# A change to a kernel

A Trainium2 kernel in raw Bass. Each change is traced through the code before it is run; then its result is given, and at the end why.

## The inputs

From the reference program:

~~~python
D_MODEL = 1024
BATCH = 1
SEQ = 1024
DEPTH = 1
GRID_W = 64
CTX_LEN = 256
HY_WIDTH = 512
HY_ORDER = 2
HY_COLS = (HY_ORDER + 1) * HY_WIDTH
S5_WIDTH = 512
S5_GROUP = 16
S5_GROUPS = S5_WIDTH // S5_GROUP
S5_STATE = 64
MIX_WIDTH = HY_WIDTH + S5_WIDTH
IN_COLS = HY_COLS + S5_WIDTH
SHORT_CONV = 3
POS_EMB_DIM = 33
FILTER_WIDTH = 64
FILTER_OUT = HY_ORDER * 2 * HY_WIDTH
DECAY_FAST = 0.3
DECAY_SLOW = 1.5
DECAY_TARGET = 1e-2
N_EXPERTS = 16
EXPERT_FF = 2816
CAPACITY_FACTOR = 2
N_MOD = 6
NORM_EPS = 1e-6
kernel_name = "hybrid_hyena_s5_ec_dit_block"
~~~

The reference program's inputs, by name, type and shape:

~~~text
x: float32 [1, 1024, 1024]
c: float32 [1, 1024]
ctx: float32 [1, 256, 1024]
c_ctx: float32 [1024]
mod_w: float32 [1, 1024, 6144]
mod_b: float32 [1, 6144]
norm1_g: float32 [1, 1024]
norm2_g: float32 [1, 1024]
w_in: float32 [1, 1024, 2048]
w_out: float32 [1, 1024, 1024]
conv_w: float32 [1, 3, 1536]
conv_b: float32 [1, 1536]
hy_w1: float32 [1, 33, 64]
hy_b1: float32 [1, 64]
hy_freq: float32 [1, 2, 64]
hy_w2: float32 [1, 64, 64]
hy_b2: float32 [1, 64]
hy_w3: float32 [1, 64, 2048]
hy_b3: float32 [1, 2048]
hy_bias: float32 [1, 2, 512]
s5_lam_re: float32 [1, 2, 32, 64]
s5_lam_im: float32 [1, 2, 32, 64]
s5_log_step: float32 [1, 2, 32]
s5_b_re: float32 [1, 2, 32, 64, 16]
s5_b_im: float32 [1, 2, 32, 64, 16]
s5_c_re: float32 [1, 2, 32, 16, 64]
s5_c_im: float32 [1, 2, 32, 16, 64]
s5_d: float32 [1, 512]
s5_glu_w: float32 [1, 512, 512]
s5_glu_b: float32 [1, 512]
router_w: float32 [1, 1024, 16]
ex_w_gate: float32 [1, 16, 1024, 2816]
ex_w_up: float32 [1, 16, 1024, 2816]
ex_w_down: float32 [1, 16, 2816, 1024]
final_g: float32 [1024]
~~~

## The kernel

This version passes the check below. Parts that the changes do not touch are left out, as marked.

~~~python
import math
from contextlib import ExitStack
import concourse.bass as bass
import numpy as np
from concourse import mybir
F32 = mybir.dt.float32
F32R = mybir.dt.float32r
I32 = mybir.dt.int32
U32 = mybir.dt.uint32
ALU = mybir.AluOpType
ACT = mybir.ActivationFunctionType
AX = mybir.AxisListType
P = 128
# ... lines 14 to 19 left out
HY = 512
# ... lines 21 to 67 left out
    tt = np.linspace(0.0, 1.0, SEQ, dtype=np.float32)[t].astype(np.float64)
# ... lines 69 to 78 left out
class Links:
    def __init__(self, eng, sem):
        self.eng, self.sem, self.n = eng, sem, 0
    def __call__(self, ins):
        self.n += 1
        ins.then_inc(self.sem, 1)
        self.eng.wait_ge(self.sem, self.n)
def bcast(ap, shape):
    return ap.unsqueeze(len(shape) - 1).to_broadcast(shape)
class Core:
    def __init__(self, nc, ctx, ins, consts, out):
        self.nc, self.ctx, self.i, self.c, self.out = nc, ctx, ins, consts, out
        self.base = -(-nc.sbuf_base // 32) * 32
        self.arena = ctx.enter_context(nc.sbuf_tensor("arena", [P, 206 * 256], F32))
        self.ps = ctx.enter_context(nc.psum_tensor("psum", [P, 8, 512], F32))
        a = self.arena
        kb = 256
        def at(first, n, start=0):
            return a[:, int((start + first) * kb):int((start + first) * kb) + int(n * kb)]
        self.at = at
# ... lines 99 to 109 left out
        self.ident = small[:, 128:256]
# ... lines 111 to 129 left out
        self.x1_d, self.x2_d = dram("scratch_x1", P, 8, HY), dram("scratch_x2", P, HQ, SEQ)
# ... lines 131 to 137 left out
        self.tables_in, self.local_put = kept("k_tables_in"), kept("k_local")
        self.tokens_got = [kept(f"k_x{s}") for s in range(5)]
        self.first_weights = kept("k_w0")
# ... lines 141 to 147 stand in the diff
    def end_stage(self):
        if self.stage_sems:
            self.nc.clear_and_free_semaphores(self.stage_sems)
            self.nc.all_engine_barrier()
        self.stage_sems = []
def prepare(k):
    nc, ps = k.nc, k.ps
# ... lines 155 to 157 left out
    tt, ts, stt = nc.vector.tensor_tensor, nc.vector.tensor_scalar, nc.vector.scalar_tensor_tensor
    sd = k.greg.rearrange("p (w j c) -> p w j c", w=2, j=8)
# ... lines 160 to 163 left out
    hid0, hid1 = (k.at(56 + 4 * i, 4)[0:FW, :] for i in range(2))
    feats = k.at(64, 4)[0:FEATS, :]
    half = k.at(64, 4).rearrange("p (w c) -> p w c", w=2)
# ... lines 167 to 176 stand in the diff
    silu_c = k.at(136, 1).rearrange("p (k m) -> p k m", k=KD)
    sel = k.at(137, 1)[:, 0:P]
    acc = k.at(138, 2)
# ... lines 180 to 200 left out
    cneg = par[:, 512:1024].rearrange("p (c h) -> p c h", c=NC)
    wmod = k.i["mod_w"].rearrange("l (k p) n -> p (l k) n", p=P)
    loaded, ready, turned, silu, colsd, hload, hmm, hready, sine, sload, rload, spread, sturned, bturned, brawd, ctd, bbd = (
# ... lines 204 to 209 stand in the diff
        k.sem("s_" + n) for n in ("aready", "adone", "cneg", "ot", "ep", "bd", "tr", "lmm", "ev", "put_out"))
    put_in, put_lw, sput = k.tables_in, k.local_put, k.spec_put
    xin = k.at(100, 8).rearrange("p (s n) -> p s n", s=2)
    xgot = [k.sem(f"a_x{i}") for i in range(2)]
    ss, mean, root = (k.sem("a_" + n) for n in ("ss", "mean", "root"))
    dmm, cp, done = (k.sem("d_" + n) for n in ("mm", "cp", "done"))
    wgot = [k.sem(f"a_w{s}") for s in range(NSLOT)]
    biasin = [k.sem(f"a_bias{s}") for s in range(2)]
    dgot = [k.sem(f"d_got{s}") for s in range(2)]
    row_banks = (6, 0)
    def table(eng, link, out, q, d, cre, cim, first, sign, s0, s1):
        cols = slice(d * PAIRS + QA * q, d * PAIRS + QA * q + QA)
        e = slice(first[d], first[d] + T)
# ... lines 223 to 231 left out
        eng.tensor_tensor(o[0], o[0], m0, ALU.subtract)
# ... lines 233 to 235 left out
    with nc.Block() as block:
        @block.sync
        def _(sp):
# ... lines 239 to 241 left out
            def unit(u):
                c4, kk = divmod(u, 8)
                if u >= NSLOT:
                    sp.wait_ge(used, u - NSLOT + 1)
                sp.dma_start(wbuf[:, u % NSLOT], wmod[:, kk, c4 * 2 * D:(c4 + 1) * 2 * D]).then_inc(wgot[u % NSLOT], 16)
            def bias(c4):
                if c4 == 1:
                    sp.wait_ge(ready, 9)
                else:
                    sp.wait_ge(tr, 1)
                for g in range(4):
                    n = c4 * 2 * D + g * 512
                    sp.dma_start(mod_rows[32 * g:32 * g + 1, c4 % 2, :], k.i["mod_b"][0:1, n:n + 512]).then_inc(biasin[c4 % 2], 16)
            def row_out(c4):
                sp.wait_ge(ev, c4 + 1)
                for g in range(4):
                    r, h = divmod(4 * (c4 - 1) + g, 2)
                    sp.dma_start(k.mod_d[r:r + 1, h * 512:h * 512 + 512], mod_rows[32 * g:32 * g + 1, c4 % 2, :]).then_inc(rowput, 16)
            def dft(h):
                if h >= 2:
                    sp.wait_ge(dmm, 3 * (h - 2) + 3)
                sp.dma_start(ring[:, h % 2, 0:1536], k.c["dft_filter"][h % 4].rearrange("p m k n -> p (m k n)")).then_inc(dgot[h % 2], 16)
# ... lines 264 to 268 left out
            def hyb(order):
                sp.wait_ge(kmm, 8 * order + 8)
# ... lines 271 to 281 left out
            sp.dma_start(k.ident, k.c["identity"]).then_inc(loaded, 16)
# ... lines 283 to 286 left out
            unit(0)
# ... lines 288 to 290 left out
            for r, name in enumerate(("s5_b_re", "s5_b_im")):
                sp.dma_start(raw[32 * r:32 * r + 32, :], k.i[name][0].rearrange("d (a w) p h -> (d a) (w p h)", w=2)).then_inc(rload, 16)
            for r, name in enumerate(("s5_c_re", "s5_c_im")):
                sp.dma_start(raw[64 + 32 * r:96 + 32 * r, :], k.i[name][0].rearrange("d (a w) h p -> (d a) (w h p)", w=2)).then_inc(rload, 16)
# ... lines 295 to 316 stand in the diff
            unit(18)
            row_out(1)
            dft(4)
            unit(19)
# ... lines 321 to 326 stand in the diff
            row_out(2)
# ... lines 328 to 333 stand in the diff
            c = FIRST_CHUNK
            sp.dma_start(k.w_in_first, k.i["w_in"].rearrange("l (k p) n -> p (l k) n", p=P)[:, :, c * P:(c + 1) * P]).then_inc(k.first_weights, 16)
# ... lines 336 to 339 left out
        def _(pool):
# ... lines 341 to 343 left out
            nc.gpsimd.memset(hid2[FW:FW + 1, :], 1.0).then_inc(ready, 1)
# ... lines 345 to 361 left out
                pool.wait_ge(otd, q + 1)
                pool.dma_start(k.s5_out[q], ot.rearrange("p r d a n -> p (r d a n)")).then_inc(put_out, 16)
# ... lines 364 to 370 stand in the diff
            for q in range(4):
                tables(q)
            pool.wait_ge(put_out, 64)
        @block.tensor
        def _(pe):
            def unit(u):
                c4, kk = divmod(u, 8)
                pe.wait_ge(wgot[u % NSLOT], 16 * (u // NSLOT + 1))
                if kk == 0 and c4:
                    pe.wait_ge(ev, c4)
                for g in range(4):
                    last = nc.tensor.matmul(ps[32 * g:32 * g + 32, 4, :], silu_c[:, kk, :], wbuf[:, u % NSLOT, g * 512:(g + 1) * 512], start=kk == 0, stop=kk == KD - 1)
                last.then_inc(used, 1)
            def kernel_rows(order, j):
                n = 8 * order + j
# ... lines 386 to 400 stand in the diff
                pe.wait_ge(accd, order + 1)
                pe.wait_ge(kf, 8 * order + 8)
                last = nc.tensor.matmul(ps[:, 6, :], sel, acc, start=True, stop=True)
                if order:
                    for q in range(HQ):
                        last = nc.tensor.matmul(ps[:, 7, q:q + 1], acc[:, q * P:(q + 1) * P], sel[:, 0:1], start=True, stop=True)
                last.then_inc(amm, 1)
            def step(i):
# ... lines 409 to 413 left out
                seq = sd[:, 0 if s >= 3 else 1]
# ... lines 415 to 421 left out
            def quarter(q):
                pe.wait_ge(afree, q // 2 + 1)
                pe.wait_ge(epd, q + 1)
                for i in range(4):
# ... lines 426 to 428 left out
                    for a in range(QA):
                        last = nc.tensor.transpose(ps[:, 6 + i % 2, a * P:(a + 1) * P], ep[:, r, d, a, :], k.ident)
# ... lines 431 to 439 left out
                for i, (r, d) in enumerate(((0, 0), (1, 0), (0, 1), (1, 1))):
# ... lines 441 to 448 left out
            nc.tensor.transpose(ps[:, 0, 0:NROWS], rows, k.ident[0:NROWS, 0:NROWS]).then_inc(turned, 1)
# ... lines 450 to 455 left out
            unit(0)
            pe.wait_ge(sine, 1)
            for h in range(2):
                last = nc.tensor.matmul(ps[0:FW, 6 + h, :], w2, hid2[0:FW, h * 512:(h + 1) * 512], start=True, stop=True)
            last.then_inc(hmm, 1)
            pe.wait_ge(spread, 1)
            nc.tensor.transpose(ps[:, 1, 0:96], srows, k.ident[0:96, 0:96]).then_inc(sturned, 1)
            pe.wait_ge(rload, 64)
            for h in range(NH):
                last = nc.tensor.transpose(ps[:, 2 + h // 8, (h % 8) * 64:(h % 8) * 64 + 64], raw[0:64, :].rearrange("p (n h) -> p h n", h=NH)[:, h, :], k.ident[0:64, 0:64])
            pe.wait_ge(colsd, 2)
            for h in range(NH):
                for w in range(2):
                    last = nc.tensor.matmul(ps[NP * w:NP * w + NP, h // 8, (h % 8) * 64:(h % 8) * 64 + 64],
# ... lines 470 to 476 stand in the diff
                kernel_rows(0, j)
# ... lines 478 to 509 stand in the diff
                    row_sums(1, j - 3)
                    row_sums(1, j - 2)
# ... lines 512 to 517 stand in the diff
            step(13)
            column_sums(1)
            step(14)
# ... lines 521 to 528 left out
        def _(act):
            act.dma_start(w1, k.i["hy_w1"][0]).then_inc(hload, 16)
            act.dma_start(feats, k.c["feats_t"]).then_inc(hload, 16)
            for i, src in enumerate((k.i["hy_b1"], k.i["hy_b2"], k.i["hy_freq"][0, 0:1], k.i["hy_freq"][0, 1:2])):
# ... lines 533 to 537 left out
            def sine_of(layer):
                act.wait_ge(hready, layer + 1)
                nc.scalar.activation(hid2[0:FW, :], hid1, ACT.Sin, scale=TURN).then_inc(sine, 1)
            def absolute(order, j):
                n = 8 * order + j
                act.wait_ge(kf, n + 1)
                if j == 0:
                    act.wait_ge(edge, order + 1)
                if n >= 3:
                    act.wait_ge(summed, n - 2)
                nc.scalar.activation(ab[j % 3], sd[:, :, j, :], ACT.Abs).then_inc(absd, 1)
            def total(order):
                act.wait_ge(summed, 8 * order + 8)
                nc.scalar.activation(acc, ps[:, 5, :], ACT.Copy).then_inc(accd, 1)
# ... lines 552 to 563 left out
            def half_of(i):
# ... lines 565 to 567 left out
                nc.scalar.activation(half[:, (i // 3) % 2, :], ps[:, 1, :], ACT.Copy).then_inc(cp, 1)
            def quarter(q):
                for i in range(4):
# ... lines 571 to 574 left out
                    nc.scalar.activation(et[:, r, d], ps[:, 6 + i % 2, :].rearrange("p (a n) -> p a n", a=QA), ACT.Copy).then_inc(sev, 1)
                act.wait_ge(sev, 5 * q + 4)
                act.dma_start(k.s5_in[q], et.rearrange("p r d a n -> p (r d a n)")).then_inc(put_in, 16)
                act.wait_ge(lmm, q + 1)
                if q:
                    act.wait_ge(put_lw, 16 * q)
# ... lines 581 to 588 stand in the diff
            nc.scalar.activation(dt, lt[:, 64:96], ACT.Exp).then_inc(adone, 1)
            for j in range(8):
                absolute(0, j)
                if j == 2:
                    act.wait_ge(aready, 2)
                    nc.scalar.activation(sc[0], sc[0], ACT.Exp).then_inc(adone, 1)
                if j == 4:
# ... lines 596 to 606 stand in the diff
            half_of(9)
            quarter(1)
            for j in range(8):
# ... lines 610 to 628 left out
        def _(dve):
            link = Links(dve, own)
            def hidden(layer):
                dve.wait_ge(hmm, layer + 1)
                z = ps[0:FW, 6:8, :].rearrange("p b n -> p (b n)")
                link(ts(hid0, z, vec[:, layer:layer + 1], vec[:, 4 + layer:5 + layer], ALU.add, ALU.mult))
                link(ts(hid1, hid0, ROUND, ROUND, ALU.add, ALU.subtract))
                tt(hid1, hid0, hid1, ALU.subtract).then_inc(hready, 1)
            def kernel_rows(order, j):
                n = 8 * order + j
                dve.wait_ge(kmm, n + 1)
                b = row_banks[j % 2]
                tt(sd[:, 0, j, :], ps[:, b, :], decay[:, j, :], ALU.mult)
# ... lines 642 to 649 stand in the diff
            def add_bias_tap(order):
                dve.wait_ge(amm, order + 1)
                dve.wait_ge(hybin, 16 * (order + 1))
                dve.wait_ge(kf, 8 * order + 8)
                link(tt(tapped, tap, ps[0:1, 6, :], ALU.mult))
                tt(sd[0:1, 0, 0, :], sd[0:1, 0, 0, :], tapped, ALU.add).then_inc(sdr, 1)
# ... lines 656 to 659 left out
            def mod_row(c4):
                dve.wait_ge(used, 8 * c4 + 8)
                dve.wait_ge(biasin[c4 % 2], 64)
                r = mod_rows[:, c4 % 2, :]
                tt(r, ps[:, 4, :], r, ALU.add).then_inc(ev, 1)
            def even(i):
# ... lines 666 to 669 left out
                tt(even_m[h % 2], ps[:, 0, :], half[:, h % 2, :], ALU.subtract).then_inc(done, 1)
                dve.wait_ge(done, i + 1)
            def odd(i):
# ... lines 673 to 677 left out
                if s == 1:
                    tt(o[:, 1, :], b, even_p[0], ALU.add)
                    tt(o[:, 3, :], b, even_p[0], ALU.subtract).then_inc(done, 1)
                elif s == 2:
                    tt(o[:, 1, :], b, even_m[0], ALU.subtract)
                    tt(o[:, 3, :], b, even_m[0], ALU.add).then_inc(done, 1)
                elif s == 4:
                    tt(o[:, 0, :], even_p[1], b, ALU.add)
                    tt(o[:, 2, :], even_p[1], b, ALU.subtract).then_inc(done, 1)
                else:
                    tt(o[:, 0, :], even_m[1], b, ALU.add)
                    tt(o[:, 2, :], even_m[1], b, ALU.subtract).then_inc(done, 1)
# ... lines 690 to 696 left out
            def diagonals(q):
# ... lines 698 to 701 left out
                for w in range(2):
                    p = slice(NP * w, NP * w + NP)
# ... lines 704 to 716 left out
            def steps1():
                for s in (sc[1], sc[2]):
                    link(ts(pre, s, ROUND, ROUND, ALU.add, ALU.subtract))
                    link(tt(s, s, pre, ALU.subtract))
                ts(w0, tau, float(T), None, ALU.mult).then_inc(aready, 1)
                dve.wait_ge(aready, 3)
                link(ts(w1s, w0, ROUND, ROUND, ALU.add, ALU.subtract))
                tt(k.tau8, w0, w1s, ALU.subtract)
                ts(cneg, ct[:, 1], -1.0, None, ALU.mult)
# ... lines 726 to 730 left out
            def factors():
                lr, li = lt[:, 0:32], lt[:, 32:64]
                link(ts(w0, pre[:, :, 1], -1.0, None, ALU.add))
# ... lines 734 to 739 left out
                link(tt(q1, q1, w1s, ALU.subtract))
# ... lines 741 to 746 left out
            def scaled_inputs():
# ... lines 748 to 753 left out
                tt(bbar[:, 0], bbar[:, 0], sb[0], ALU.subtract)
                link(tt(bbar[:, 1], bbar[:, 1], sb[1], ALU.add))
                nc.vector.tensor_copy(w0[:, 0:1], w1s[:, 0:1]).then_inc(bbd, 1)
            def modulation_columns():
                dve.wait_ge(tr, 1)
                r = ROWS["mod_b"][0]
                z = ps[:, 3, :].rearrange("p (b g r) -> p g b r", b=4, g=4)[:, :, :, 0:2]
                link(tt(k.mod_cols.rearrange("p (g b) w -> p g b w", g=4), z, bcast(k.cols[:, r:r + 16].rearrange("p (g b) -> p g b", g=4), [P, 4, 4, 2]), ALU.add))
                r = ROWS["norm1"][0]
                for w in range(2):
                    last = nc.vector.scalar_tensor_tensor(k.scale1[:, w, :], k.mod_cols[:, 8:16, w], 1.0, k.cols[:, r:r + 8], ALU.add, ALU.mult)
                last.then_inc(colsd, 1)
            nc.vector.memset(w3[FW:P, :], 0.0).then_inc(zeroed, 1)
            nc.vector.memset(hid2[FW:P, :], 0.0).then_inc(zeroed, 1)
            dve.wait_ge(turned, 1)
            dve.wait_ge(silu, 1)
            nc.vector.tensor_copy(k.cols, ps[:, 0, 0:NROWS]).then_inc(colsd, 1)
            dve.wait_ge(hload, 16 * 7)
            link(ts(vec[:, 4:6], vec[:, 2:4], INV_TURN, None, ALU.mult))
            hidden(0)
# ... lines 774 to 783 stand in the diff
                last = nc.vector.tensor_copy(ct[:, r], craw[:, r])
            last.then_inc(ctd, 1)
            dve.wait_ge(kload, 16)
            extras = {1: steps0, 3: steps1, 6: steps2}
            for j in range(8):
# ... lines 789 to 791 left out
                if j == 1:
                    dve.wait_ge(ctd, 1)
# ... lines 794 to 800 stand in the diff
            add_bias_tap(0)
            odd(1)
            odd(2)
            states_table(0, 0)
            even(3)
# ... lines 806 to 811 stand in the diff
            odd(7)
            odd(8)
# ... lines 814 to 818 left out
            odd(11)
            for j in range(8):
# ... lines 821 to 826 stand in the diff
            even(12)
            add_bias_tap(1)
            odd(13)
# ... lines 830 to 846 left out
            ts(r, r, 1.0 / D, EPS, ALU.mult, ALU.add).then_inc(mean, 1)
            dve.wait_ge(root, 1)
            nc.vector.reciprocal(r, r)
def mix(k):
    nc, ps = k.nc, k.ps
# ... lines 852 to 857 left out
    last_unit = [max(i for i, (x, _) in enumerate(units) if x == n) for n in range(NCT)]
    ends = {i: n for n, i in enumerate(last_unit)}
# ... lines 860 to 869 left out
    h = [k.over(f"p_h{i}", at, 4, F32).rearrange("p (k t) -> p k t", k=KD) for i, at in enumerate((152, 156, 25))]
    x_high, x_low = (k.over(f"p_x{n}", 48 + 32 * i, 32).rearrange("p (k t) -> p k t", k=KD) for i, n in enumerate(("high", "low")))
    c_high, c_low = (k.over(f"p_c{n}", 176 + 8 * i, 8).rearrange("p (k t) -> p k t", k=KD) for i, n in enumerate(("high", "low")))
    wraw = [k.w_in_first] + [k.over(f"p_wraw{s}", 128 + 4 * s, 4, F32).rearrange("p (k n) -> p k n", k=KD) for s in range(1, NW)]
    wlow = [k.over(f"p_wlow{s}", 128 + 4 * s, 4).rearrange("p (k n) -> p k n", k=KD) for s in range(NW)]
    whigh = [k.over(f"p_whigh{s}", 140 + 4 * s, 4).rearrange("p (k n) -> p k n", k=KD) for s in range(NW)]
# ... lines 876 to 891 left out
    wgot = [k.first_weights] + [k.sem(f"p_w{s}") for s in range(1, NW)]
    uout = [k.sem(f"p_uout{s}") for s in range(3)]
    x1o, x2o = ([k.sem(f"p_{n}out{q}") for q in range(HQ)] for n in ("x1", "x2"))
    norm, tr, ev, hhi, hlo = (k.sem("p_" + n) for n in ("norm", "tr", "ev", "hhi", "hlo"))
    mm, mid, conv, own, whi, wlo, vtr, vev, pre = (k.sem("p_" + n) for n in ("mm", "mid", "conv", "own", "whi", "wlo", "vtr", "vev", "pre"))
    tgot, ogot = k.sem("q_in"), k.sem("q_out")
    ugot = [k.sem(f"q_u{b}") for b in range(3)]
    yput = [k.sem(f"q_put{b}") for b in range(2)]
    smm, sev, angs, angc, sins, omm, oev, scand, std = (k.sem("q_" + n) for n in ("smm", "sev", "angs", "angc", "sins", "omm", "oev", "scan", "std"))
# ... lines 901 to 906 left out
    with nc.Block() as block:
# ... lines 908 to 1000 left out
        def _(pe):
            def turn_tokens(n):
                pe.wait_ge(norm, n + 1)
                if n >= 2:
                    pe.wait_ge(ev, n - 1)
                for kk in range(KD):
                    last = nc.tensor.transpose(ps[:, 4 + 2 * (n % 2) + kk // 4, (kk % 4) * P:(kk % 4 + 1) * P], xn[:, n % 2, kk * P:(kk + 1) * P], k.ident)
                last.then_inc(tr, 1)
# ... lines 1009 to 1031 left out
            def states(q):
                pe.wait_ge(tgot, 16 * (q + 1))
                pe.wait_ge(ugot[q % 3], 16 * T * (q // 3 + 1))
                if q == 0:
                    pe.wait_ge(ev, NT)
# ... lines 1037 to 1092 left out
        def _(act):
            def scaled(n):
                act.wait_ge(got[n % NX], 16 * (n // NX + 1))
                if n >= 2:
                    act.wait_ge(tr, n - 1)
                nc.scalar.activation(xn[:, n % 2, :], xin[n % NX], ACT.Copy, scale=k.rstd[:, n:n + 1]).then_inc(norm, 1)
            def high_tile(n):
                act.wait_ge(ev, n + 1)
                high = c_high if n < 2 else x_high
                nc.scalar.activation(high[:, :, columns_of(n)], h[n % 3], ACT.Copy).then_inc(hhi, 1)
            def high_part(n):
# ... lines 1104 to 1106 left out
                nc.scalar.activation(whigh[n % NW], wraw[n % NW], ACT.Copy).then_inc(whi, 1)
            def middle(i):
# ... lines 1109 to 1111 left out
                if i == 12:
                    act.wait_ge(tr, NT)
# ... lines 1114 to 1120 left out
                nc.scalar.activation(z_t[:, n % NZ, 512 * s:512 * s + 512], ps[:, i % 4, :], ACT.Identity, bias=k.cols[:, rb + c:rb + c + 1], scale=k.cols[:, r0 + 12 + c:r0 + 13 + c]).then_inc(mid, 1)
            def keep(m):
# ... lines 1123 to 1127 left out
                nc.scalar.activation(k.v[:, 4 * r:4 * r + 4, q * P:(q + 1) * P], ps[:, turn_bank(m), :].rearrange("p (j c) -> p j c", j=4), ACT.Copy).then_inc(vev, 1)
# ... lines 1129 to 1134 left out
            def states(q):
# ... lines 1136 to 1140 left out
                for c in range(C):
                    act.wait_ge(smm, q * C + c + 1)
                    nc.scalar.activation(bre[:, c, :], ps[:, 4 + c % 2, 0:CH], ACT.Copy)
                    nc.scalar.activation(bim[:, c, :], ps[:, 4 + c % 2, CH:2 * CH], ACT.Copy).then_inc(sev, 1)
            def outputs(q):
# ... lines 1146 to 1148 left out
                nc.scalar.activation(ys[q % 2].rearrange("p (a w) j -> p w a j", w=2), ps[:, 6:8, 0:A * P].rearrange("p w (a j) -> p w a j", a=A), ACT.Copy).then_inc(oev, 1)
# ... lines 1150 to 1193 left out
        def _(pool):
            for n in range(NT):
# ... lines 1196 to 1198 left out
                nc.gpsimd.tensor_tensor(low[:, :, t], h[n % 3], high[:, :, t].bitcast(F32), ALU.subtract).then_inc(hlo, 1)
        flat = lambda x: x.rearrange("p c j -> p (c j)")
        @block.vector
        def _(dve):
            link = Links(dve, own)
            tt, ts = nc.vector.tensor_tensor, nc.vector.tensor_scalar
            def evacuate(n):
                dve.wait_ge(tr, n + 1)
# ... lines 1207 to 1213 left out
                last.then_inc(ev, 1)
            def low_part(n):
                dve.wait_ge(whi, n + 1)
                tt(wlow[n % NW], wraw[n % NW], whigh[n % NW].bitcast(F32), ALU.subtract).then_inc(wlo, 1)
# ... lines 1218 to 1242 left out
            def unit(i):
                if i < 12:
                    inputs(i)
                else:
                    neighbours(i)
                if i - 1 in ends and ends[i - 1] + NW < NCT:
                    low_part(ends[i - 1] + NW)
                for m in turns.get(i, []):
                    if m < 8:
                        keep(m)
            def angles(q):
# ... lines 1254 to 1261 left out
                ts(cos, sin, 0.25, None, ALU.add).then_inc(angs, 1)
                dve.wait_ge(angs, q + 1)
                link(ts(turn_t, cos, ROUND, ROUND, ALU.add, ALU.subtract))
                tt(cos, cos, turn_t, ALU.subtract).then_inc(angc, 1)
# ... lines 1266 to 1344 left out
def long_convs(k):
    nc, ps = k.nc, k.ps
# ... lines 1347 to 1362 left out
    ring = [k.sem(f"l_ring{s}") for s in range(5)]
    sgot = [k.sem(f"l_spec{f}") for f in range(4)]
    mm, cp, read, own, done, inv, fin, parts, vhi, vlo = (k.sem("l_" + n) for n in ("mm", "cp", "read", "own", "done", "inv", "fin", "parts", "vhi", "vlo"))
    xgot, rgot, ygot, wgot, ggot, pre, gel = (k.sem("l_" + n) for n in ("x", "rows", "y", "w", "gw", "pre", "gelu"))
    def bank(f):
        return 4 * (f % 2)
    with nc.Block() as block:
# ... lines 1370 to 1432 left out
        def _(pe):
            def forward(order, j):
                first = 32 * order + 8 * j
                high, low = (parts_slot[slot].rearrange("p (m k n) -> p m k n", m=4, k=4) for slot, _ in place[order, j])
                for n, mat in enumerate(mats_order):
                    pe.wait_ge(parts, first + n + 1)
# ... lines 1439 to 1445 left out
                for n, mat in enumerate(mats_order):
                    pe.wait_ge(parts, first + 4 + n + 1)
# ... lines 1448 to 1491 left out
        def _(act):
            def part(order, j, which, n):
# ... lines 1494 to 1497 left out
                nc.scalar.activation(parts_slot[slot][:, c], raw_slot[slot][:, c], ACT.Copy).then_inc(parts, 1)
            def high_signal(order, n):
                if order:
                    act.wait_ge(fin, n + 1)
                nc.scalar.activation(v_high[n], k.v[:, n, :], ACT.Copy).then_inc(vhi, 1)
            def evacuate(order, j):
# ... lines 1504 to 1509 left out
                nc.scalar.activation(half[:, j % 2, 1, :], ps[:, b + 3, :], ACT.Copy).then_inc(cp, 1)
# ... lines 1511 to 1537 left out
        def _(dve):
            link = Links(dve, own)
            tt = nc.vector.tensor_tensor
            def low_signal(order, n):
                dve.wait_ge(vhi, 8 * order + n + 1)
                tt(v_low[n], k.v[:, n, :], v_high[n].bitcast(F32), ALU.subtract).then_inc(vlo, 1)
            def combine(order, j):
# ... lines 1545 to 1551 left out
                tt(x[:, 2:4, :], at_two, half[:, j % 2], ALU.subtract).then_inc(read, 1)
# ... lines 1553 to 1563 left out
                if f != 1:
                    to = gm if f == 0 else g[:, 1, f - 2]
                    tt(to[:, 0:2, :], y[:, 0:2, :], y[:, 2:4, :], ALU.add)
                    tt(to[:, 2:4, :], y[:, 0:2, :], y[:, 2:4, :], ALU.subtract).then_inc(done, 1)
# ... lines 1568 to 1602 left out
def output_and_route(k, block):
    nc, ps = k.nc, k.ps
    NR = 2 * NE
# ... lines 1606 to 1616 left out
    red, sums = free[:, 384:416], free[:, 416:432].rearrange("p (m h) -> p m h", h=2)
# ... lines 1618 to 1626 left out
    yhi, ylo, whi, wlo, xhi, xlo = (k.sem("g_" + n) for n in ("yhi", "ylo", "whi", "wlo", "xhi", "xlo"))
    mm, sig, fin, got, omm, own, xg = (k.sem("g_" + n) for n in ("mm", "sig", "fin", "got", "omm", "own", "x"))
    rgot, ss, mean, rt, hh, tr, tev, lmm, ex, exd, atr, ftr, spilled, sel_in = (
        k.sem("r_" + n) for n in ("load", "ss", "mean", "sqrt", "h2", "tr", "tev", "lmm", "ex", "exp", "atr", "ftr", "spilled", "sel"))
    put = [k.sem(f"r_put{s}") for s in range(2)]
    scaled2, index, reversed_ = (k.sem("r_" + n) for n in ("a2", "index", "reversed"))
    padded, grouped, pev, zmm = (k.sem("r_" + n) for n in ("padded", "grouped", "part", "zmm"))
    s2 = k.sem("r_scaled")
    norm2 = k.at(168, 4)
    @block.sync
    def _(sp):
# ... lines 1638 to 1653 left out
        sp.wait_ge(tr, 16)
# ... lines 1655 to 1658 left out
    def _(act):
        nc.scalar.activation(w_high[2], wo[:, 2, :], ACT.Copy).then_inc(whi, 1)
        for q in range(4):
            nc.scalar.activation(x_high[q], k.x2t[:, q, :], ACT.Copy).then_inc(xhi, 1)
        def high_outputs(q):
            act.wait_ge(fin, 2 * q + 2)
            nc.scalar.activation(y_high[q], y5[:, q, :], ACT.Copy).then_inc(yhi, 1)
        def high_weights(q):
            act.wait_ge(fin, 2 * q + 2)
            nc.scalar.activation(w_high[4 + q], wo[:, 4 + q, :], ACT.Copy).then_inc(whi, 1)
        r = ROWS["glu_b"][0]
        for n in range(8):
# ... lines 1671 to 1674 left out
            nc.scalar.activation(sg[:, n % 4, :], ps[:, n % 4, :], ACT.Sigmoid, bias=k.cols[:, r + q:r + q + 1]).then_inc(sig, 1)
# ... lines 1676 to 1682 left out
        def squares(n):
# ... lines 1684 to 1689 left out
            nc.scalar.activation(ps[:, 3, :], x2[:, m, 512 * h:512 * h + 512], ACT.Square, accum_out=sums[:, m, h:h + 1]).then_inc(ss, 1)
# ... lines 1691 to 1693 left out
        def turned(m):
            for h in range(2):
                act.wait_ge(tr, 2 * m + h + 1)
                if m and h == 0:
                    act.wait_ge(lmm, m)
                nc.scalar.activation(h2t[:, 512 * h:512 * h + 512], ps[:, h, :], ACT.Copy).then_inc(tev, 1)
        def parts(m):
# ... lines 1701 to 1703 left out
            nc.scalar.activation(part[:, m % 2, :], ps[:, 2, P * (m % 2):P * (m % 2) + P], ACT.Copy).then_inc(pev, 1)
# ... lines 1705 to 1717 left out
        for n in range(2):
            act.wait_ge(k.weights.got[n], 32)
            w = k.weights.elements(n)
            nc.scalar.activation(k.weights.high[n][:, 0:w], k.weights.raw[n][:, 0:w], ACT.Copy).then_inc(k.weights.hi_done, 1)
        act.wait_ge(ex, 3)
        nc.scalar.activation(vrev, vals[:, ::-1], ACT.Copy).then_inc(reversed_, 1)
# ... lines 1724 to 1734 left out
        pool.indirect_dma_start(k.at(144, 4), None, k.h2, bass.IndirectOffsetOnAxis(ap=k.idx_t[:, 0:1].bitcast(U32), axis=0)).then_inc(k.weights.first_gather, 16)
        pool.sem_inc(k.weights.gather_issued, 1)
    @block.tensor
    def _(pe):
# ... lines 1739 to 1748 left out
        def turn(m):
            for h in range(2):
# ... lines 1751 to 1758 left out
                last.then_inc(tr, 1)
# ... lines 1760 to 1810 left out
    def _(dve):
        link = Links(dve, own)
        nc.vector.scalar_tensor_tensor(k.bc[:, k.A2, :], k.bc[:, k.A2, :], 1.0, norm2, ALU.add, ALU.mult).then_inc(scaled2, 1)
        nc.vector.tensor_reduce(groups, k.ident.rearrange("p (g e) -> p e g", g=4)[:, 0:NE, :], AX.X, ALU.add).then_inc(grouped, 1)
        def low_weights(kk, made):
            if made:
                dve.wait_ge(whi, made)
            nc.vector.tensor_tensor(w_low[kk], wo[:, kk, :], w_high[kk].bitcast(F32), ALU.subtract).then_inc(wlo, 1)
        def low_outputs(q):
            dve.wait_ge(yhi, q + 1)
            nc.vector.tensor_tensor(y_low[q], y5[:, q, :], y_high[q].bitcast(F32), ALU.subtract).then_inc(ylo, 1)
        for kk, made in ((3, 0), (0, 0), (1, 0), (2, 1)):
            low_weights(kk, made)
        for q in range(4):
            dve.wait_ge(xhi, q + 1)
            nc.vector.tensor_tensor(x_low[q], k.x2t[:, q, :], x_high[q].bitcast(F32), ALU.subtract).then_inc(xlo, 1)
# ... lines 1827 to 1856 left out
        def scaled(m, h):
            if m >= 2:
                dve.wait_ge(put[m % 2], 16 * (m // 2))
                dve.wait_ge(tr, 2 * m - 2)
# ... lines 1861 to 1885 left out
        nc.vector.tensor_tensor(lg, z, bcast(mx, [P, 8, NE]), ALU.subtract).then_inc(ex, 1)
# ... lines 1887 to 1908 left out
        both = ps[:, 7, 0:4 * NR].rearrange("p (n h e) -> p n h e", n=4, h=2)
        va, ib, apart, first = (upper[:, n] for n in range(4))
# ... lines 1911 to 1973 left out
def experts(k, block):
    nc, ps = k.nc, k.ps
# ... lines 1976 to 2002 left out
    used, lo_done, idxr, gat, xtr, xev, silu, amul, atr, ahi, alo, yev, put, spared = (
        k.sem("e_" + n) for n in ("used", "low", "idx", "gather", "xtr", "xev", "silu", "amul", "atr", "ahi", "alo", "yev", "put", "spared"))
    xhi = k.sem("e_xhi")
# ... lines 2006 to 2008 left out
    tile_in = [k.sem(f"z_tile{m}") for m in range(8)]
# ... lines 2010 to 2014 left out
    rows_in, ss, mean, rt, recip, scaled, by_dve, by_pool, stored, rows_done, rows_out, own = (
        k.sem("z_" + n) for n in ("rows_in", "ss", "mean", "sqrt", "recip", "scaled", "dve", "pool", "stored", "rows", "out", "own"))
    half_down, premul, eps_set, g_put = (k.sem("z_" + n) for n in ("half", "premul", "eps", "g"))
# ... lines 2018 to 2026 left out
    def _(sp):
        def loads(e, first):
            for n in range(first, UNITS):
                sp.wait_ge(used, multiplied(e, n - NS))
# ... lines 2031 to 2038 left out
        for n in range(UNITS):
            sp.wait_ge(used, multiplied(LAST, n - NS))
# ... lines 2041 to 2048 left out
        sp.wait_ge(used, multiplied(LAST, DOWN))
# ... lines 2050 to 2099 left out
    def _(pe):
# ... lines 2101 to 2116 left out
        def products(e, last_e):
            for n in range(UNITS):
# ... lines 2119 to 2172 left out
                last.then_inc(used, 1)
# ... lines 2174 to 2179 left out
        pe.sem_inc(used, NS)
# ... lines 2181 to 2184 left out
    def _(act):
        def high_part(e, n):
            act.wait_ge(got[n % NS], wt.landed(e, n))
            act.wait_ge(used, multiplied(e, n - NHI))
            w = elements(n)
            nc.scalar.activation(high[n % NHI][:, 0:w], raw[n % NS][:, 0:w], ACT.Copy).then_inc(hi_done, 1)
        def high_tokens(e):
            for h in range(2):
                act.wait_ge(xtr, 2 * e + h + 1)
                nc.scalar.activation(xt_h[:, 512 * h:512 * h + 512], ps[:, 4 + h, :], ACT.Copy).then_inc(xhi, 1)
# ... lines 2195 to 2199 left out
        def root(first, last):
            act.wait_ge(ss, last)
            nc.scalar.activation(k.rstd[:, first:last], k.rstd[:, first:last], ACT.Sqrt, scale=1.0 / D, bias=eps).then_inc(rt, 1)
        def scale(m, n):
            act.wait_ge(recip, n)
            nc.scalar.activation(tile[m], tile[m], ACT.Copy, scale=k.rstd[:, m:m + 1]).then_inc(scaled, 1)
        def step(e, last_e):
            for n in range(UNITS):
# ... lines 2208 to 2211 left out
                if last_e and n == 13:
                    nc.scalar.activation(final_g, k.bc[:, k.FG, :], ACT.Copy).then_inc(g_put, 1)
# ... lines 2214 to 2222 left out
                if n == 4:
                    act.wait_ge(used, multiplied(e, 3))
# ... lines 2225 to 2229 left out
                if n % 4 == 2 and 4 < n < DOWN:
                    c, w = n // 4, chunks[n // 4][1]
                    act.wait_ge(used, multiplied(e, n - 1))
                    act.wait_ge(amul, e * NCW + c)
                    nc.scalar.activation(tiles_of(c, sg[:, 0:w]), by_tile(c, gate(c)), ACT.Silu).then_inc(silu, 1)
                if n % 4 == 1 and 5 <= n <= DOWN + 1:
                    c = n // 4 - 1
                    act.wait_ge(atr, e * NCW + c + 1)
                    nc.scalar.activation(at_h[:, at_cols(c)], two(4, chunks[c][1]), ACT.Copy).then_inc(ahi, 1)
# ... lines 2239 to 2268 left out
        link = Links(dve, own)
# ... lines 2270 to 2375 left out
~~~

## The check

Each version is built for the chip and then run in the instruction-level simulator with its race detector on. The run must end, and the outputs must be finite and agree with the reference within bounds. A version can fail by a data race, a semaphore race, a deadlock, NaN or inf, wrong values, a read of memory that it has not written, or a refusal by the build. The simulator fills memory that was never written with NaN and refuses most reads of bytes that still belong to an earlier tile.

## Change 1, to the kernel above

~~~diff
--- before.py
+++ after.py
@@ -141,7 +141,7 @@
         self.token_slots = [at(first, 4) for first in (112, 116, 120, 124, 192)]
         self.w_in_first = self.over("p_wraw0", 128, 4, F32).rearrange("p (k n) -> p k n", k=KD)
     def over(self, name, first, n, dtype=F32R):
-        return self.nc.alloc_sbuf_tensor_at(name, [P, n * 256], dtype, offset=self.base + first * 1024)[:, :]
+        return self.nc.alloc_sbuf_tensor_at(name, [P, n * 256], dtype, offset=self.base + int(first * 1024))[:, :]
     def sem(self, name):
         self.stage_sems.append(self.nc.alloc_semaphore(name=name))
         return self.stage_sems[-1]
@@ -167,10 +167,14 @@
     tap, tapped = (k.at(at, 2)[0:1, :] for at in (68, 70))
     ab = [k.at(at, 4).rearrange("p (w c) -> p w c", w=2) for at in (72, 76, 140)]
     hid2 = k.at(80, 4)
+    hid_high, hid_low = k.over("a_hidhigh", 191.5, 4), k.over("a_hidlow", 80, 4)
     w3 = k.at(84, 8)
     forward, backward = ([w3[:, (2 * order + d) * HY:(2 * order + d + 1) * HY] for order in range(2)] for d in range(2))
     sums = [k.at(68, 2), forward[0]]
     differences = [k.at(70, 2), backward[0]]
+    both = [k.at(68, 4), k.at(84, 4)]
+    both_high = [k.over(f"a_bothhigh{order}", at, 4) for order, at in enumerate((166.5, 88))]
+    both_low = [k.over(f"a_bothlow{order}", at, 4) for order, at in enumerate((68, 84))]
     decay = k.at(92, 16).rearrange("p (j c) -> p j c", j=8)
     wbuf = k.at(108, 24).rearrange("p (s n) -> p s n", s=NSLOT)
     mod_rows = k.at(132, 4).rearrange("p (s n) -> p s n", s=2)
@@ -204,6 +208,7 @@
         k.sem("a_" + n) for n in ("rows", "const", "turned", "silu", "cols", "hload", "hmm", "hready", "sine", "sload", "rload", "spread",
                                   "sturned", "bturned", "braw", "ct", "bbar"))
     w3got, joined, edge, largest_of, zeroed = (k.sem("a_" + n) for n in ("w3", "joined", "edge", "largest", "zeroed"))
+    hid_hi, hid_lo, both_hi, both_lo = (k.sem("a_" + n) for n in ("hidhi", "hidlo", "bothhi", "bothlo"))
     used, ev, tr, rowput, kload, kmm, kf, absd, summed, asum, accd, amm, afree, sdr, own, pown, hybin = (
         k.sem("a_" + n) for n in ("used", "ev", "tr", "rowput", "kload", "kmm", "kf", "abs", "summed", "asum", "acc", "amm", "afree", "sd", "own", "pown", "hyb"))
     aready, adone, cn, otd, epd, bdd, str_, lmm, sev, put_out = (
@@ -295,22 +300,21 @@
             sp.dma_start(decay, k.c["decay"]).then_inc(kload, 16)
             unit(1)
             unit(2)
-            for u in range(3, 7):
-                unit(u)
+            unit(3)
+            unit(4)
             dft(0)
             dft(1)
             bias(1)
-            for u in range(7, 11):
+            for u in range(5, 8):
                 unit(u)
             hyb(0)
-            unit(11)
-            unit(12)
-            bias(2)
-            unit(13)
+            for u in range(8, 11):
+                unit(u)
             dft(2)
-            unit(14)
+            for u in range(11, 15):
+                unit(u)
+            dft(3)
             unit(15)
-            dft(3)
             unit(16)
             spec_out(0)
             unit(17)
@@ -321,6 +325,7 @@
             unit(20)
             dft(5)
             spec_out(1)
+            bias(2)
             for u in range(21, NU):
                 unit(u)
             hyb(1)
@@ -328,6 +333,7 @@
             dft(6)
             dft(7)
             sp.wait_ge(used, NU)
+            sp.wait_ge(kmm, 16)
             for n, xin_slot in enumerate(k.token_slots):
                 src = k.i["x"][0, (n - 2) * P:(n - 1) * P, :] if n >= 2 else k.i["ctx"][0, n * P:(n + 1) * P, :]
                 sp.dma_start(xin_slot, src).then_inc(k.tokens_got[n], 16)
@@ -364,7 +370,7 @@
             pool.wait_ge(w3got, 32)
             for order in range(2):
                 if order:
-                    pool.wait_ge(kmm, 1)
+                    pool.wait_ge(joined, 1)
                 link(nc.gpsimd.tensor_tensor(sums[order], forward[order], backward[order], ALU.add))
                 nc.gpsimd.tensor_tensor(differences[order], backward[order], forward[order], ALU.subtract).then_inc(joined, 1)
             pool.wait_ge(bbd, 1)
@@ -386,15 +392,19 @@
                 if n >= 2:
                     pe.wait_ge(kf, n - 1)
                 if j == 0:
-                    pe.wait_ge(joined, order + 1)
-                    if order:
-                        pe.wait_ge(accd, 1)
-                    nc.tensor.matmul(ps[0:1, 5, :], hid2[:, 0:1], forward[order], start=True, stop=True)
-                for d, w in enumerate((sums[order], differences[order])):
-                    last = nc.tensor.matmul(ps[:, row_banks[j % 2] + d, :], hid2[:, j * P:(j + 1) * P], w, start=True, stop=True)
+                    pe.wait_ge(both_lo, order + 1)
+                t = slice(j * P, (j + 1) * P)
+                for d in range(2):
+                    c = slice(d * HY, (d + 1) * HY)
+                    o = ps[:, row_banks[j % 2] + d, :]
+                    nc.tensor.matmul(o, hid_high[:, t], both_high[order][:, c], start=True, stop=False)
+                    nc.tensor.matmul(o, hid_high[:, t], both_low[order][:, c], start=False, stop=False)
+                    last = nc.tensor.matmul(o, hid_low[:, t], both_high[order][:, c], start=False, stop=True)
                 last.then_inc(kmm, 1)
             def row_sums(order, j):
                 pe.wait_ge(largest_of, 8 * order + j + 1)
+                if order and j == 0:
+                    pe.wait_ge(accd, 1)
                 g = j % 4
                 nc.tensor.matmul(ps[32 * g:32 * g + 32, 5, :], k.ones[:, 0:32], ab[j % 3][:, 0, :], start=j < 4, stop=j >= 4).then_inc(summed, 1)
             def column_sums(order):
@@ -470,7 +480,7 @@
                                             raw[64:128, (w * NH + h) * NP:(w * NH + h + 1) * NP], k.ident[64:128, 64:128], start=True, stop=True)
             last.then_inc(bturned, 1)
             unit(1)
-            pe.wait_ge(sine, 2)
+            pe.wait_ge(hid_lo, 1)
             for j in range(8):
                 if j == 1:
                     pe.wait_ge(ctd, 1)
@@ -478,32 +488,32 @@
                 if j in (3, 5, 7):
                     row_sums(0, j - 3)
                     row_sums(0, j - 2)
-                unit(2 + j)
+                if j % 2:
+                    unit(2 + j // 2)
             pe.wait_ge(brawd, 1)
-            pe.wait_ge(ev, 1)
-            for b in range(4):
-                last = nc.tensor.transpose(ps[:, 3, b * P:(b + 1) * P], mod_rows[:, 0, b * P:(b + 1) * P], k.ident)
-            last.then_inc(tr, 1)
             pe.wait_ge(kf, 8)
-            pe.wait_ge(colsd, 3)
             step(0)
             row_sums(0, 6)
             row_sums(0, 7)
-            unit(10)
+            unit(6)
             step(1)
             column_sums(0)
-            unit(11)
+            unit(7)
             step(2)
+            unit(8)
             pe.wait_ge(sdr, 1)
-            units_at = {3: 12, 4: 13, 6: 14, 7: 15, 9: 16, 10: 17}
+            units_at = {3: (9, 10), 4: (11, 12), 5: (13,), 6: (14,), 7: (15,), 9: (16,), 10: (17,)}
             for i in range(3, 12):
                 step(i)
-                if i in units_at:
-                    unit(units_at[i])
+                for u in units_at.get(i, ()):
+                    unit(u)
                 if i % 6 == 5:
                     quarter(i // 6)
             pe.wait_ge(done, 12)
             pe.wait_ge(sev, 10)
+            for b in range(4):
+                last = nc.tensor.transpose(ps[:, 3, b * P:(b + 1) * P], mod_rows[:, 0, b * P:(b + 1) * P], k.ident)
+            last.then_inc(tr, 1)
             for j in range(8):
                 kernel_rows(1, j)
                 if j in (3, 5, 7):
@@ -512,6 +522,7 @@
                 if j < 6:
                     unit(18 + j)
             pe.wait_ge(kf, 16)
+            pe.wait_ge(colsd, 3)
             step(12)
             row_sums(1, 6)
             row_sums(1, 7)
@@ -581,8 +592,16 @@
                 nc.scalar.activation(lw, ps[:, 6, 0:LAGS], ACT.Copy).then_inc(sev, 1)
                 act.wait_ge(sev, 5 * q + 5)
                 act.dma_start(k.s5_local[QA * q:QA * q + QA].rearrange("a w n -> (a w) n"), lw).then_inc(put_lw, 16)
+            def high_rows(order):
+                act.wait_ge(joined, order + 1)
+                nc.scalar.activation(both_high[order], both[order], ACT.Copy).then_inc(both_hi, 1)
             sine_of(0)
+            high_rows(0)
             sine_of(1)
+            act.wait_ge(sine, 2)
+            act.wait_ge(spread, 1)
+            act.wait_ge(sturned, 1)
+            nc.scalar.activation(hid_high, hid2, ACT.Copy).then_inc(hid_hi, 1)
             act.wait_ge(bturned, 1)
             nc.scalar.activation(k.at(178.5, 4), ps[:, 2:4, :].rearrange("p b n -> p (b n)"), ACT.Copy).then_inc(brawd, 1)
             act.wait_ge(aready, 1)
@@ -596,11 +615,11 @@
                     act.wait_ge(aready, 3)
                     nc.scalar.activation(sc[1], sc[1], ACT.Sin, scale=TURN)
                     nc.scalar.activation(sc[2], sc[2], ACT.Sin, scale=TURN).then_inc(adone, 1)
-                if j == 5:
-                    act.wait_ge(used, 8)
-                    nc.scalar.activation(mod_rows[:, 0, :], ps[:, 4, :], ACT.Copy).then_inc(ev, 1)
+            high_rows(1)
             half_of(0)
             total(0)
+            act.wait_ge(used, 8)
+            nc.scalar.activation(mod_rows[:, 0, :], ps[:, 4, :], ACT.Copy).then_inc(ev, 1)
             half_of(3)
             quarter(0)
             half_of(6)
@@ -642,8 +661,12 @@
                 tt(sd[:, 1, j, :], ps[:, b + 1, :], decay[:, j, :], ALU.mult).then_inc(kf, 1)
                 if j == 0:
                     dve.wait_ge(kf, n + 1)
-                    tt(sd[0:1, 0, 0, :], ps[0:1, 5, :], decay[0:1, 0, :], ALU.mult)
-                    stt(sd[0:1, 1, 0, :], ps[0:1, 5, :], -1.0, decay[0:1, 0, :], ALU.mult, ALU.mult).then_inc(edge, 1)
+                    link(ts(acc[0:1, :], sd[0:1, 1, 0, :], 0.5, None, ALU.mult))
+                    link(stt(sd[0:1, 0, 0, :], sd[0:1, 0, 0, :], 0.5, acc[0:1, :], ALU.mult, ALU.subtract))
+                    ts(sd[0:1, 1, 0, :], sd[0:1, 0, 0, :], -1.0, None, ALU.mult).then_inc(edge, 1)
+            def low_rows(order):
+                dve.wait_ge(both_hi, order + 1)
+                tt(both_low[order], both[order], both_high[order].bitcast(F32), ALU.subtract).then_inc(both_lo, 1)
             def largest(order, j):
                 dve.wait_ge(absd, 8 * order + j + 1)
                 tt(ab[j % 3][:, 0, :], ab[j % 3][:, 0, :], ab[j % 3][:, 1, :], ALU.max).then_inc(largest_of, 1)
@@ -774,10 +797,13 @@
             dve.wait_ge(sload, 64)
             nc.vector.tensor_copy(srows[64:96, :].rearrange("p (w n) -> p w n", w=2), bcast(steprow, [32, 2, NP])).then_inc(spread, 1)
             hidden(1)
+            low_rows(0)
             dve.wait_ge(sturned, 1)
             nc.vector.tensor_copy(lt, ps[:, 1, 0:96]).then_inc(colsd, 1)
             dve.wait_ge(colsd, 2)
             nc.vector.tensor_copy(q0, lt[:, 64:96]).then_inc(aready, 1)
+            dve.wait_ge(hid_hi, 1)
+            tt(hid_low, hid2, hid_high.bitcast(F32), ALU.subtract).then_inc(hid_lo, 1)
             dve.wait_ge(bturned, 1)
             craw = ps[:, 0:2, :].rearrange("p b n -> p (b n)").rearrange("p (h r c) -> p r c h", h=NH, r=2)
             for r in range(2):
@@ -794,7 +820,6 @@
                 if j in extras:
                     extras[j]()
             largest(0, 7)
-            modulation_columns()
             factors()
             scaled_inputs()
             even(0)
@@ -806,6 +831,7 @@
             states_table(0, 1)
             diagonals(0)
             odd(4)
+            low_rows(1)
             odd(5)
             even(6)
             states_table(1, 0)
@@ -821,6 +847,8 @@
                 kernel_rows(1, j)
                 if j:
                     largest(1, j - 1)
+                if j == 3:
+                    modulation_columns()
             largest(1, 7)
             mod_row(2)
             states_table(2, 0)
~~~

### Trace

1. Hunks in order.
- `over` takes a fractional KiB.
- New buffers: `hid_high` 191.5–195.5, `hid_low` 80–84 (on `hid2`), `both` 68–72 and 84–88, `both_high` 166.5–170.5 and 88–92, `both_low` on `both`.
- Four new semaphores.
- Sync queue: units, `dft`, `bias(2)` reordered; `sp.wait_ge(kmm, 16)` added before the token loads.
- Pool: order 1 waits `joined` 1 instead of `kmm` 1.
- PE: `kernel_rows` becomes three F32R products per half; the bank 5 edge product goes; `row_sums` gains the `accd` wait; units move; the bank 3 transposes move behind step 11; `colsd` 3 moves to before `step(12)`.
- ACT: `high_rows`, `hid_high` added; the `mod_rows` copy moves.
- DVE: new edge arithmetic through `acc`, `low_rows`, `hid_low`, and `modulation_columns` moved to j == 3 of order 1.

2. Offsets and shapes. 191.5·1024 = 196096 and 166.5·1024 = 170496, both exact. Each buffer is 1024 fp32 columns, 4 KiB. `both[0]` joins `sums[0]` (68–70) and `differences[0]` (70–72); `both[1]` joins 84–86 and 86–88. `c = slice(d * HY, (d + 1) * HY)` therefore picks sum, then difference, matching the old pair. All new buffers end below 206.

3. Does Pool overwrite `forward[0]` too soon? `sums[1]` is `forward[0]`; its old readers were Pool and the edge matmul. The matmul is gone, and `joined` 1 fires on `differences[0]`, Pool's last read. `differences[1]` replaces `backward[0]` in the same order, after the linked sum.

4. `both_high[1]` lies on forward[1] and backward[1]. ACT's `high_rows(1)` waits `joined` 2, after both Pool reads. `both_low[1]` is written in place by `tt(both_low[order], both[order], both_high[order].bitcast(F32), ...)` after `both_hi` 2. Each element is read where it is written, so the subtraction is sound. PE waits `both_lo` 2.

5. `both_low[0]` shares 68–72 with `tap` and `tapped`. `hyb(0)` waits `kmm` 8, which is the last order 0 product; `tapped` is written only after `hybin`. Ordered.

6. `hid_high` reads all 128 rows of `hid2`. Rows 0–63 come from ACT, closed by `act.wait_ge(sine, 2)`. Row 64 comes from Pool's memset, ahead of `joined` 1 on a FIFO queue, and `high_rows(0)` waited for that. The DVE zeroing precedes `hready`. `hid_low` waits `hid_hi` and overwrites `hid2` in place; PE's layer-two read ended before `hmm` 2, which `hidden(1)` took. PE waits `hid_lo` 1 before row 0.

7. Startup cycle? ACT: sine 1, `joined` 1, sine 2, `spread`, `sturned`, `hid_high`, `bturned`. DVE: `spread`, `hidden(1)`, `both_hi` 1, `sturned`, `colsd` 2, `hid_hi`, `hid_lo`, `bturned`. PE: `hmm`, `sturned`, `colsd` 2, `bturned`, unit 1, `hid_lo`. Every awaited increment stands earlier in its owner's queue, so there is no cycle.

8. Operands: F32R copies by ACT, F32R differences by DVE, [128,128] stationary against [128,512] moving, start on the first and stop on the third. Banks 6/7 or 0/1 each hold one complete group before the next begins. The same high/low pattern appears in `mix`. The omitted term is low times low, which is tiny.

9. Edge values, with f, b, decay d. Before: sd0 = (f+b)d, sd1 = (b−f)d. `acc` = 0.5(b−f)d; sd0 becomes 0.5(f+b)d − 0.5(b−f)d = fd; sd1 = −fd. That equals the old fd and −fd. Links order the dependent DVE operations; `kf` orders the first.

10. Is `acc` free? Order 0: `total(0)` follows `summed` 8, which follows `edge`. Order 1: PE's `column_sums(0)` read ends at `amm` 1, awaited by `add_bias_tap(0)` earlier on DVE. `total(1)` follows `edge` 2.

11. Bank 5: the removed `accd` wait is now in `row_sums(1, 0)`, before the first overwrite. Banks 6 and 7 at `kernel_rows(0, 0)`: `hid_lo` follows `hidden(1)`, their last reader.

12. Weight slots: 24 KiB over 8 KiB units gives 3, so unit u needs `used` u−2. PE runs units 0, 1, then 2–5 at j = 1, 3, 5, 7, then 6, 7, 8, then 9–17. Sync unit 8 needs `used` 6 after `hyb(0)`'s `kmm` 8: unit 5 is at j = 7. Unit 10 needs 8: unit 7. `dft(2)` needs `dmm` 3, step 2. Unit 14 needs 12: unit 11 at step 4. `dft(3)` needs `dmm` 6, step 5, whose unit 13 was already queued. Unit 18 needs 16: unit 15 at step 7. The chain runs.

13. `ev` 1 now follows `total(0)` and `used` 8. PE issues `column_sums(0)`, then unit 7, whose load preceded `hyb(0)`; then step 2; then unit 8 waits `ev` 1. ACT needs only unit 7, so no cycle. Unit 16 still follows step 9 and unit 15 step 7, so the `mod_row(1)` relation is unchanged.

14. `bias(2)` overwrites `mod_rows[:, 0]` after `tr`. PE reaches `tr` with units up to 17, loaded earlier; units 18–20 also precede `bias(2)` in the queue. Unit 21 follows it and is used only at j == 3. PE saw `ev` 1 in unit 8, so the removed wait is covered.

15. Bank 3: `done` 12 and `sev` 10 precede the transposes; no printed kernel row, row sum or unit uses it afterwards. DVE reads it at j == 3 and `pe.wait_ge(colsd, 3)` holds `step(12)`. The `tr` DVE needs precedes `kernel_rows(1, 0)`.

16. `hid_high` overlaps the token slot at 192; `sp.wait_ge(kmm, 16)` closes that. At its beginning, the `sturned` wait covers the transposed `srows`.

17. Two things remain unseen. The owner of 166.5–170.5, and other owners of 191.5–195.5, stand in lines left out. `dft(0)` is now issued after `used` 2 instead of 4, and the address of `ring` is left out; PE's raw transposes precede unit 1, but ACT's second sine need not. Neither yields a demonstrated overlap.

18. Forecast: the printed dependencies close and the arithmetic is equivalent. The riskiest new access is the long-lived `hid_high` under the token slot, closed by the `kmm` 16 wait. Residual risk is an unseen aliasing owner, which could appear as a data race or as a refused read. A pass is expected.

Verdict before the run: it passes the check (chance of passing: 71 in 100).

### Result

The version passed the check.

## Why change 1 passed

A near version deadlocked:

~~~text
DeadlockException: Deadlock detected!
simulate(): machine quiescent with 60 timeline(s) still parked — deadlock:
  core 0 I-1083: parked on SemWait { wait: SyncWait { sync_type: semaphore, id: 138, ant_name: Some("a_joined"), wait_mode: sem_ge_imm, wait_value: Some(2), wait_reg: None }, receive_overhead_ns: 8 }
  core 0 I-119: parked on SemWait { wait: SyncWait { sync_type: semaphore, id: 146, ant_name: Some("a_used"), wait_mode: sem_ge_imm, wait_value: Some(2), wait_reg: None }, receive_overhead_ns: 0 }
[cut]
~~~

From that version to this one:

~~~diff
--- before.py
+++ after.py
@@ -371,5 +371,5 @@
             for order in range(2):
                 if order:
-                    pool.wait_ge(kmm, 1)
+                    pool.wait_ge(joined, 1)
                 link(nc.gpsimd.tensor_tensor(sums[order], forward[order], backward[order], ALU.add))
                 nc.gpsimd.tensor_tensor(differences[order], backward[order], forward[order], ALU.subtract).then_inc(joined, 1)
@@ -594,5 +594,5 @@
                 act.dma_start(k.s5_local[QA * q:QA * q + QA].rearrange("a w n -> (a w) n"), lw).then_inc(put_lw, 16)
             def high_rows(order):
-                act.wait_ge(joined, 2 * order + 2)
+                act.wait_ge(joined, order + 1)
                 nc.scalar.activation(both_high[order], both[order], ACT.Copy).then_inc(both_hi, 1)
             sine_of(0)
~~~

The easiest break is the startup ring through `joined`. ACT's `high_rows(0)` must run before `sine_of(1)`; DVE's `low_rows(0)` waits for its `both_hi`; PE's first `kernel_rows` waits for `both_lo`. Pool increments `joined` once per order, so 2 in all. `act.wait_ge(joined, order + 1)` asks for 1, then 2.

The near version asked for `2 * order + 2`, that is 2 and 4, while Pool waited `kmm` 1 before its second join. ACT then waits for `joined` 2, Pool for `kmm` 1, PE for `colsd` 2 on its way to `both_lo`, DVE for `both_hi`, ACT again. The message fits: one wait on `a_joined` at 2, which is `high_rows(0)`. The wait on `a_used` at 2 is likely the sync queue's `unit(4)`: DVE stops in `low_rows(0)` before its second `colsd`, so PE never reaches `unit(1)`.

By the counts, the ACT line is the essential one. Changing only Pool's wait would leave `high_rows(1)` asking for 4 of 2; changing only ACT's would open the ring (neither was run). The deciding rule, that a wait needs a reachable count, comes from the code. Dropping `kmm` is safe because the edge matmul that read `forward[0]` is gone.

The trace in hindsight. Step 7 decided it: ACT's first wait on `joined` is for 1, which Pool reaches with no PE result. Step 3 showed why Pool's second join may overwrite `forward[0]`. Step 7 left Pool's own wait out of its list, so the ring of the near version was closed by the count but not followed through `kmm`.

Step 16's remark on `srows` and step 17's doubts rest on left-out lines: the owners of 166.5–170.5 and 191.5–195.5, and the address of `ring`. The pass shows no conflict there that the checker reports; it settles nothing about the chip.

To carry over. When a stage is inserted between a producer and its consumer on other engines, count the increments the producer makes in all and before its own first wait on that consumer, and compare each inserted wait with both counts.
